# A change to a kernel

A Trainium2 kernel in raw Bass. Each change is traced through the code before it is run; then its result is given, and at the end why.

## The inputs

From the reference program:

~~~python
D_MODEL = 1024
BATCH = 1
SEQ = 256
DEPTH = 1
GLA_HEADS = 4
GLA_DK = 128
GLA_DV = 256
GLA_RANK = 16
GLA_TAU = 16.0
GLA_CHUNK = 64
MOBA_HEADS = 8
MOBA_DH = 64
MOBA_BLOCK = 256
MOBA_TOPK = 3
MOBA_Q_CHUNK = 16
REL_BUCKETS = 32
REL_MAX_DIST = 128
D_FF = 2816
CONV_W = 3
EPS = 1e-6
N_BRANCHES = 2
NEG_INF = -1e30
GLA_QK_W = GLA_HEADS * GLA_DK
GLA_V_W = GLA_HEADS * GLA_DV
MOBA_W = MOBA_HEADS * MOBA_DH
IN_SPLITS = (GLA_QK_W, GLA_QK_W, GLA_V_W, GLA_V_W, GLA_RANK, MOBA_W, MOBA_W, MOBA_W, N_BRANCHES * D_MODEL)
D_IN = 2 * GLA_QK_W + 2 * GLA_V_W + GLA_RANK + 3 * MOBA_W + N_BRANCHES * D_MODEL
D_MIX = D_MODEL
SB_HEADS = 8
SB_HEAD_DIM = 64
SB_WIDTH = SB_HEADS * SB_HEAD_DIM
POOL_WINDOWS = (2, 4, 8, 16)
POOL_GROUPS = len(POOL_WINDOWS)
POOL_WIDTH = D_MIX - SB_WIDTH
POOL_GROUP_DIM = POOL_WIDTH // POOL_GROUPS
IN_PROJ_COLS = 3 * SB_WIDTH + POOL_WIDTH
Q_BLOCK = 128
N_MEM = 256
MEM_HEADS = 4
MEM_HEAD_DIM = D_MODEL // MEM_HEADS
N_EXPERTS = 32
TOP_K = 4
def setup_inputs(seed=0):
    out = dict(first_inputs(seed))
    for name, value in second_inputs(seed + 1).items():
        if name != "x":
            out[name + "_2"] = value
    for name, value in third_inputs(seed + 2).items():
        if name != "x":
            out[name + "_3"] = value
    return out
def setup_inputs(seed=0):
    import zlib
    import numpy as np
    out = dict(_drawn_inputs(seed))
    spreads = {}
    factors = {'g_mem_q_2': 3.033,
     'b_expert_in_2': 5.637,
     'b_expert_out_2': 5.234,
     'l0_ffn1_norm_3': 3.948,
     'l0_a_q_norm_3': 8.0,
     'l0_a_k_norm_3': 8.0,
     'l0_idx_k_norm_3': 4.017,
     'l0_b_q_norm_3': 6.838,
     'l0_b_k_norm_3': 7.09,
     'l0_b_lq1_3': 3.402,
     'l0_b_lk1_3': 4.471,
     'l0_b_subln_3': 5.632,
     'l0_mem_norm_3': 8.0,
     'l0_mem_src_norm_3': 8.0,
     'l0_mem_q_norm_3': 8.0,
     'l0_mem_k_norm_3': 8.0,
     'l0_ffn2_norm_3': 7.668,
     'l1_ffn1_norm_3': 8.0,
     'l1_mix_norm_3': 8.0,
     'l1_c_q_norm_3': 8.0,
     'l1_c_k_norm_3': 8.0,
     'l1_c_rel_bias_3': 2.872,
     'l1_mem_norm_3': 8.0,
     'l1_mem_src_norm_3': 8.0,
     'l1_mem_q_norm_3': 8.0,
     'l1_mem_k_norm_3': 8.0,
     'l1_ffn2_norm_3': 28.255}
    for name, (base, spread) in spreads.items():
        noise = np.random.default_rng([zlib.crc32(name.encode()), seed]).standard_normal(out[name].shape)
        drawn = base * np.exp(spread * noise) if base else spread * noise
        out[name] = jnp.asarray(drawn.astype(out[name].dtype))
    for name, factor in factors.items():
        out[name] = (out[name] * factor).astype(out[name].dtype)
    return out
~~~

## The kernel

This version passes the check below. Parts that the changes do not touch are left out, as marked.

~~~python
import math
from contextlib import ExitStack
import numpy as np
import concourse.bass as bass
from concourse import mybir
F32 = mybir.dt.float32
ALU = mybir.AluOpType
ACT = mybir.ActivationFunctionType
AX_X = mybir.AxisListType.X
P = 128
T = 256
D = 1024
KT = D // P
CH = 4096
SLOTS = 5
PRE_SLOTS = 3
NEG = -1e30
FF = 2816
FT = FF // P
E = 32
LOT = 64
# ... lines 22 to 28 left out
    at, out = 0, {}
# ... lines 30 to 173 left out
        self.filled, self.emptied = filled, emptied
        self.fills, self.of = [0] * 8, {}
    def begin(self, pe, key, bank):
        n = self.fills[bank]
        if n:
            pe.wait_ge(self.emptied[bank], n)
        self.fills[bank] += 1
        self.of[key] = (bank, n)
        return bank
    def skip(self, bank, times):
        self.fills[bank] += times
    def wait_filled(self, eng, key):
        bank, n = self.of[key]
        eng.wait_ge(self.filled[bank], n + 1)
        return bank
    def wait_emptied(self, eng, key):
        bank, n = self.of[key]
        eng.wait_ge(self.emptied[bank], n + 1)
def build(nc, stream, small_d, const_d, onehot_d, x_d, mem2_d, mem3_d, b_down_d, tables_d, out_d):
    n_chunks = stream.shape[0]
    with ExitStack() as ctx:
        def sb(name, cols, parts=P):
            return ctx.enter_context(nc.sbuf_tensor(f"sb_{name}", [parts, cols], F32))
        WEIGHTS = sb("weights", SLOTS * CH + 2 * 1024 + KT * T)
        W = [WEIGHTS[:, s * CH:(s + 1) * CH] for s in range(SLOTS)]
        EX, TR, O = (WEIGHTS[:, SLOTS * CH + a:SLOTS * CH + b] for a, b in ((0, 1024), (1024, 2048), (2048, 4096)))
        X, H, SQ = sb("x", KT * T), sb("h", KT * T), sb("squares", KT * T)
        Q, K, R = sb("q", KT * T), sb("k", KT * T), sb("r", KT * T)
        V = sb("v", 3072)
        A = sb("a", 8192)
        RSTD, RSTD_X, BOTH_GAINS = sb("rstd", T + 2), sb("rstd_x", T), sb("both_gains", 18)
        ST, SM, REV = sb("stats", 64), sb("softmax_stats", 32), sb("reversal", P)
        NUMS = ctx.enter_context(nc.sbuf_tensor("sb_numbers", [P, 1 + 2 * MORE_LOTS], mybir.dt.int32))
        small, const = sb("small", N_SMALL), sb("const", N_CONST)
        PS = [ctx.enter_context(nc.psum_tensor(f"ps{b}", [P, 512], F32)) for b in range(8)]
        sems = {}
        def sem(name):
            if name not in sems:
                sems[name] = ctx.enter_context(nc.semaphore(name))
            return sems[name]
        banks = Banks([sem(f"bank{b}_filled") for b in range(8)], [sem(f"bank{b}_emptied") for b in range(8)])
        loaded = [sem(f"slot{s}_loaded") for s in range(SLOTS)]
        released = sem("chunks_released")
        def S(name, a=0, b=None):
            lo, hi = SMALL[name]
            return small[:, lo + a:hi if b is None else lo + b]
# ... lines 220 to 222 left out
        def tile(buf, i, n=1):
            return buf[:, i * T:(i + n) * T]
# ... lines 225 to 228 left out
        FACTOR, TOKEN_FACTOR = RSTD[:, 0:T], [RSTD[:, T + t:T + t + 1] for t in range(2)]
# ... lines 230 to 250 left out
        def norm_done(eng, name):
            norm_part(eng, name, norm_parts(name) - 1)
# ... lines 253 to 265 left out
        norm(dict(name="n_gla", src=O, n=8, group=2, mat=ones, inv=1 / 256, eps=eps6, gain=gain_of("gla_out"), dst=O))
# ... lines 267 to 271 left out
        norm(dict(name="n_sb", src=O, n=4, group=4, mat=ones, inv=1 / 512, eps=eps5, gain=gain_of("g_sb"), dst=O))
        norm(dict(name="n_pool", src=O[:, 4 * T:], n=4, group=4, mat=ones, inv=1 / 512, eps=eps5,
                  gain=gain_of("g_pool"), dst=O[:, 4 * T:]))
# ... lines 275 to 292 left out
        norm(dict(name="l0_nik", src=R[:, 4 * T:], n=1, group=1, mat=block64, inv=1 / 64, eps=eps6,
                  gain=lambda i: S("idx_k"), dst=R[:, 4 * T:]))
        norm(dict(name="l0_nsub", src=O[:, 4 * T:], n=4, group=1, mat=ones, inv=1 / 128, eps=eps6,
                  gain=gain_of("b_subln", False), dst=O[:, 4 * T:]))
# ... lines 297 to 331 left out
        GLA = dict(EP=A[:, 4096:5120], EN=A[:, 5120:6144], KE=A[:, 6144:7168], KTOK=A[:, 7168:8192],
# ... lines 333 to 343 left out
        SCALED = Q[:, 0:1024]
        STICK = T + P
        def stick(h, kind):
            at = (4 * (h % 2) + kind) * 512
# ... lines 348 to 355 left out
        PAIR = 2 * LOT
# ... lines 357 to 371 left out
        class Lots:
# ... lines 373 to 375 left out
            def sem(self, name):
                return sem(f"{self.tag}_{name}")
            def fill(self, i, bank, k):
                return i * PAIR_FILLS[bank] + (self.base[bank] + k)
            def wait_filled(self, eng, i, fill):
                eng.wait_ge(self.filled[fill[0]], self.fill(i, *fill) + 1)
            def wait_emptied(self, eng, i, fill):
                eng.wait_ge(self.emptied[fill[0]], self.fill(i, *fill) + 1)
# ... lines 384 to 394 left out
        COMBINED = [(Q[:, 0:1024], Q[:, 1024:2048], K[:, 0:1024]), (K[:, 1024:2048], O[:, 0:1024], O[:, 1024:2048])]
        TOKEN_SUMS, KEPT = [V[:, i * 512:(i + 1) * 512] for i in range(4)], [V[:, (8 + i) * T:(9 + i) * T] for i in range(4)]
# ... lines 397 to 400 left out
        BY_FEATURE = {"ka": (K, None), "qb": (Q[:, 4 * T:], 0.125), "kb": (K[:, 4 * T:], None), "ra": (R, None),
                      "u2": (R, None), "k2": (R[:, 4 * T:], None)}
        for l in ("l0", "l1"):
            PROJECTED[l] = [(f"{l}_q", 1), (f"{l}_k", 0), (f"{l}_k", 1), (f"{l}_v", 0), (f"{l}_v", 1)]
            BY_TOKEN[f"{l}_v"] = lambda t: V[:, t * 1024:(t + 1) * 1024]
            BY_FEATURE[f"{l}_q"], BY_FEATURE[f"{l}_k"] = (Q, None), (K, None)
        four = [O[:, 0:1024], O[:, 1024:2048], V[:, 2048:3072], EX[:, :]]
        spare = [W[PRE_SLOTS][:, i * 1024:(i + 1) * 1024] for i in range(4)]
        FOUR_SPARE = {"b1": spare, "b2": spare, "l0": four, "l1": four}
        SUMS_AT = {"b1": W[PRE_SLOTS + 1][:, 0:2048], "b2": W[PRE_SLOTS + 1][:, 0:2048], "l0": A[:, 6144:8192], "l1": R[:, 0:2048]}
        kept_early = [W[PRE_SLOTS + 1][:, 2048 + i * T:2048 + (i + 1) * T] for i in range(4)]
        kept_late = [TR[:, i * T:(i + 1) * T] for i in range(4)]
        PROJECT_KEPT = {"b1": kept_early, "b2": kept_early, "l0": kept_late, "l1": kept_late}
        BY_LOG = ("n_pool", "n_sb", "l0_nq", "l0_nk", "l1_nq", "l1_nk")
        SCALED_BEFORE, n_scaled = {}, 0
        for l in ("b1", "b2", "l0", "l1"):
# ... lines 417 to 420 left out
        def units_scaled(eng, name, n):
            eng.wait_ge(sem("units_scaled"), SCALED_BEFORE[name] + n)
# ... lines 423 to 428 stand in the diff
        DOWN_BANK = {1: 4, 5: 5, 2: 6, 6: 7, 4: 3, 3: 1, 7: 2}
        ACT_SUMS = [R[:, i * 1024:(i + 1) * 1024] for i in range(2)]
        PARTIAL = [V[:, 2048:2560], V[:, 2560:3072]]
        block = ctx.enter_context(nc.Block())
        @block.tensor
        def _(pe):
            chunk = [0]
            pending = [0]
            ring = [0]
# ... lines 438 to 464 left out
            def ring_bank(key):
                b = ring[0] % 4
                ring[0] += 1
                return banks.begin(pe, key, b)
            def fm(name, src, chunks, pairs=False, norm=None, between={}):
                for c in range(chunks):
                    w = next_chunk()
                    for u in range(2):
                        b = ring_bank((name, 2 * c + u))
                        for m in range(2):
                            col = m * 256 + u * P if pairs else (2 * u + m) * P
                            for k in range(KT):
                                if norm and c == u == m == 0 and k % 2 == 0:
                                    norm_part(pe, norm, k // 2)
                                if name == "qa" and c == u == m == 0 and k == 4:
                                    pe.wait_ge(loaded[0], 16)
                                ins = mm(PS[b][:, m * T:(m + 1) * T], w[:, k * 512 + col:k * 512 + col + P],
                                         src[k], k == 0, k == KT - 1)
                        ins.then_inc(banks.filled[b], 1)
                        if u:
                            end_chunk()
                        if 2 * c + u in between:
                            between[2 * c + u]()
# ... lines 488 to 517 left out
            def layer_memory_half(l, n):
                u, second = n // 2, n % 2
# ... lines 520 to 551 left out
            def down(name, src, before={}, between={}, ready=lambda k: None):
# ... lines 553 to 555 left out
                for c in range(-(-n // 4)):
# ... lines 557 to 564 left out
                    for k, m in order:
# ... lines 566 to 572 left out
                        if k in between and m == KT - 1:
                            between[k]()
                    end_chunk()
            def begin_norm(name):
                norm_number[name], squares_number[name] = norm_count[0], squares_count[0]
                squares_count[0] += norm_parts(name)
                if NORMS[name]["dst"] is not None:
                    norm_count[0] += norm_parts(name)
            def late_sums(name):
                b = ring_bank((name, 0))
                pe.wait_ge(sem("squares_summed"), LATE[name] + 1)
                if name == "n_mix":
                    pe.wait_ge(sem("const_loaded"), 16)
                if name != "n_moe":
                    mm(PS[b][:, 0:T], ones, tile(SQ, 0), True, False, True)
                for t in range(2):
                    ins = mm(PS[b][:, T + t:T + t + 1], SQ[:, t * P:(t + 1) * P], ones[:, 0:1],
                             name == "n_moe" and t == 0, True, True)
                ins.then_inc(banks.filled[b], 1)
            def head_sums(name):
                begin_norm(name)
                b = ring_bank((name, 0))
                pe.wait_ge(sem("norm_squares"), squares_number[name] + 2)
                for i in range(4):
                    for t in range(2):
                        ins = mm(PS[b][:, 2 * i + t:2 * i + t + 1], SQ[:, i * T + t * P:i * T + (t + 1) * P],
                                 ones[:, 0:1], True, True, True)
                ins.then_inc(banks.filled[b], 1)
            def source_sums(name):
                begin_norm(name)
                late_sums(name)
            def first_sums(name):
                b = ring_bank((NORMS[name]["first"]["name"], 0))
                for t in range(2):
                    ins = mm(PS[b][:, t * P:(t + 1) * P], ones, R[:, t * P:(t + 1) * P], True, True)
                ins.then_inc(banks.filled[b], 1)
            def sums(name):
# ... lines 610 to 612 left out
                for u in range(-(-groups // 2)):
                    b = ring_bank((name, u))
# ... lines 615 to 694 left out
            def values(name, a, h, probs, ready):
                b = banks.begin(pe, (name, "out", h), 7)
# ... lines 697 to 706 left out
            def seven_products(name, c):
                g = sevens[0]
                sevens[0] += 1
# ... lines 710 to 717 stand in the diff
                    return lambda k, m: w[:, (4 * k_half + k) * 512 + n_half * T + m * P:(4 * k_half + k) * 512 + n_half * T + m * P + P]
# ... lines 719 to 725 stand in the diff
                    for m in range(2):
                        for k in range(4):
# ... lines 728 to 733 stand in the diff
                    pe.wait_ge(sem("tokens_summed"), 4 * token_sets[0])
                pe.wait_ge(sem("combined"), 4 * n_combined + 4)
                product(fifth, combined(t1), summed(s1), begins=True).then_inc(sem("products"), 1)
                product(second, raw(1, 0), tokens(0, 1), begins=True, ends=True).then_inc(banks.filled[second], 1)
                pe.wait_ge(sem("kept"), 3 * g + 1)
                product(common, combined(t2), summed(s2)).then_inc(sem("products"), 1)
                product(fourth, combined(t4), tokens(1, 1), begins=True, ends=True).then_inc(banks.filled[fourth], 1)
                pe.wait_ge(sem("kept"), 3 * g + 2)
                product(fifth, raw(1, 1), summed(s4), ends=True).then_inc(banks.filled[fifth], 1)
                pe.wait_ge(sem("kept"), 3 * g + 3)
                product(common, raw(0, 1), summed(s3), ends=True).then_inc(banks.filled[common], 1)
                end_chunk()
            def project_seven(l, i, between=lambda: None):
# ... lines 747 to 751 left out
                seven_at[name, c], seven_number[name, c] = last_load[0], g
                n_combined = combined_number[name, c] = len(combined_number)
                t1, t2, t4 = project_buffers(l, i)
                s1, s2, s3, s4 = [SUMS_AT[l][:, j * 512:(j + 1) * 512] for j in range(4)]
                common, fifth, second, fourth = [banks.begin(pe, (name, role, c), 4 + j if i % 2 == 0 else 7 - j)
                                                 for j, role in enumerate(("common", "fifth", "second", "fourth"))]
                def raw(k_half, n_half):
                    at = lambda k: (4 * k_half + k) * 512 + n_half * T
# ... lines 760 to 762 left out
                def tokens(t_half, k_half):
                    at = lambda k: (4 * k_half + k) * T + t_half * P
# ... lines 765 to 777 left out
                product(common, raw(0, 0), tokens(0, 0), begins=True).then_inc(sem("products"), 1)
# ... lines 779 to 782 left out
                product(fifth, combined(t1), summed(s1), begins=True).then_inc(sem("products"), 1)
                product(second, raw(1, 0), tokens(0, 1), begins=True, ends=True).then_inc(banks.filled[second], 1)
                pe.wait_ge(sem("kept"), 3 * g + 1)
                product(common, combined(t2), summed(s2)).then_inc(sem("products"), 1)
                product(fourth, combined(t4), tokens(1, 1), begins=True, ends=True).then_inc(banks.filled[fourth], 1)
                pe.wait_ge(sem("kept"), 3 * g + 2)
                product(fifth, raw(1, 1), summed(s4), ends=True).then_inc(banks.filled[fifth], 1)
                between()
                pe.wait_ge(sem("kept"), 3 * g + 3)
                product(common, raw(0, 1), summed(s3), ends=True).then_inc(banks.filled[common], 1)
                end_chunk()
            def down_seven(name, ready):
                for c, tiles_ in enumerate(DOWN_TILES):
# ... lines 796 to 798 left out
                    half_n, first, last = len(tiles_) // 2, c == 0, c == len(DOWN_TILES) - 1
                    pe.wait_ge(sem(ready), tiles_[-1] + 1)
                    t1, t2, t4 = COMBINED[(c + 1) % 2]
                    s1, s2, s3, s4 = [ACT_SUMS[c % 2][:, i * T:(i + 1) * T] for i in range(4)]
                    def raw(k_half, n_half):
                        at = lambda k, m: (k_half * half_n + k) * D + n_half * 512 + m * P
# ... lines 805 to 807 left out
                    def tokens(t_half, k_half):
                        at = lambda k: (tiles_[0] + k_half * half_n + k) * T + t_half * P
# ... lines 810 to 1034 left out
            banks.wait_emptied(pe, ("vb", "common", 0))
# ... lines 1036 to 1038 left out
            pe.wait_ge(sem("gla_out"), 1)
            down("branch_a", tiles(O, 8))
            banks.wait_emptied(pe, ("moba", "out", 3))
# ... lines 1042 to 1050 stand in the diff
            first_sums("n_mix2")
            for i in range(3):
                project_seven("b2", i)
# ... lines 1054 to 1056 left out
            banks.wait_emptied(pe, ("v2", "common", 0))
            for i in range(8 + 2):
                if i < 8:
                    b = banks.begin(pe, ("sb_z", i), 4 + i % 2)
# ... lines 1061 to 1064 left out
                    if i == 0:
                        norm_done(pe, "n_memkv2")
# ... lines 1067 to 1089 left out
            down("w_out2", tiles(O[:, 4 * T:], 4) + tiles(O, 4),
                 ready=lambda k: k % 2 == 0 and norm_part(pe, "n_pool" if k < 4 else "n_sb", k % 4 // 2),
                 between={1: lambda: sums("n_sb")})
# ... lines 1093 to 1149 left out
                def begin(fill):
                    pe.wait_ge(L.emptied[fill[0]], L.fill(i, *fill))
                    return PS[fill[0]]
# ... lines 1153 to 1347 left out
        def _(act):
# ... lines 1349 to 1356 left out
            def copy(key, dst, src=lambda b: PS[b][:, :], func=ACT.Copy, scale=1.0):
                b = banks.wait_filled(act, key)
                act.activation(dst, src(b), func, scale=scale).then_inc(banks.emptied[b], 1)
# ... lines 1360 to 1405 left out
            def late_root(name):
                n = NORMS[name]
                b = banks.wait_filled(act, (name, 0))
                cols = slice(T if name == "n_moe" else 0, T if name == "n_memkv2" else T + 2)
                act.activation(n.get("factors", RSTD)[:, cols], PS[b][:, cols], ACT.Sqrt, bias=n["eps"],
                               scale=n["inv"]).then_inc(banks.emptied[b], 1)
# ... lines 1412 to 1478 left out
                def keep(i, b):
                    act.activation(KEPT[i], PS[b][:, 0:T], ACT.Copy).then_inc(sem("kept"), 1)
# ... lines 1481 to 1492 left out
                    act.wait_ge(sem("products"), 3 * g + 1)
# ... lines 1494 to 1496 left out
                    act.wait_ge(sem("products"), 3 * g + 2)
# ... lines 1498 to 1502 left out
                    act.wait_ge(sem("products"), 3 * g + 3)
# ... lines 1504 to 1509 left out
            def conv_silu(j):
                act.wait_ge(sem("conv_summed"), j + 1)
                act.activation(TR[:, (j % 2) * T:(j % 2 + 1) * T], EX[:, (j % 2) * 512:(j % 2) * 512 + T],
                               ACT.Silu).then_inc(sem("conv_silu"), 1)
            def memory(l, qn, before):
# ... lines 1515 to 1517 left out
                if l != "b2":
                    squares_only(f"{l}_nmq", x_ready(f"{name}_q"))
                    b = banks.wait_filled(act, (f"{l}_nmq", 0))
                    act.activation(RQ, PS[b][:, 0:8], ACT.Sqrt, bias=NORMS[f"{l}_nmq"]["eps"],
                                   scale=1.0).then_inc(banks.emptied[b], 1)
                softmax(name)
            def project_kept(l, i, meanwhile=lambda: None):
# ... lines 1525 to 1527 left out
                kept = PROJECT_KEPT[l]
                def keep(j, b, ins_sem):
                    if name in BY_TOKEN:
                        ins = act.activation(kept[j], PS[b][:, 0:T], ACT.Identity, scale=TOKEN_FACTOR[(0, 1, 0, 1)[j]])
                    else:
                        ins = act.activation(kept[j], PS[b][:, 0:T], ACT.Copy)
                    ins.then_inc(ins_sem, 1)
# ... lines 1535 to 1537 left out
                common, _ = banks.of[name, "common", c]
                fifth, _ = banks.of[name, "fifth", c]
                act.wait_ge(sem("products"), 3 * g + 1)
                last_read("second")
                keep(0, common, sem("kept"))
                act.wait_ge(sem("products"), 3 * g + 2)
                last_read("common")
                keep(1, fifth, sem("kept"))
                meanwhile()
                act.wait_ge(sem("products"), 3 * g + 3)
                last_read("fifth")
                keep(2, common, sem("kept"))
                fourth = banks.wait_filled(act, (name, "fourth", c))
# ... lines 1551 to 1563 left out
            for t in range(2):
                b = banks.wait_filled(act, ("z", t))
                t1 = GLA["T1"][:, t * 512:(t + 1) * 512]
                link(act.activation(t1, PS[b][:, :], ACT.Abs))
                link(act.activation(t1, t1, ACT.Exp, scale=-1.0))
                act.activation(t1, t1, ACT.Ln, bias=1.0).then_inc(sem("gla_softplus"), 1)
# ... lines 1570 to 1572 left out
            for u in range(2):
                b = banks.wait_filled(act, ("cum", u))
                act.activation(GLA["EP"][:, u * 512:(u + 1) * 512], PS[b][:, :], ACT.Exp, scale=1 / 16).then_inc(sem("gla_exp"), 1)
                act.activation(GLA["EN"][:, u * 512:(u + 1) * 512], PS[b][:, :], ACT.Exp, scale=-1 / 16).then_inc(banks.emptied[b], 1)
# ... lines 1577 to 1601 left out
                in_place("ra", R, u, ACT.Silu)
            softmax_pairs("moba")
            for u in range(8):
# ... lines 1605 to 1627 stand in the diff
            late_root("n_mix2")
            first_root("n_mix2")
            token_factors("n_mix2")
            for i in range(3):
                project_kept("b2", i)
            act.add_instruction(mybir.InstLoadActFuncSet(act_func_set_id=6, name=nc.get_next_instruction_name(),
                                                         engine=mybir.EngineType.Activation, ins=[], outs=[]))
            for i in range(8 + 1):
                if i < 8:
                    b = banks.wait_filled(act, ("sb_z", i))
                    t1 = stick(i, 0)
                    if i >= 2:
                        act.wait_ge(sem("sb_w"), i - 1)
                    link(act.activation(t1, PS[b][:, 0:STICK], ACT.Abs))
                    link(act.activation(t1, t1, ACT.Exp, scale=-1.0))
                    act.activation(t1, t1, ACT.Ln, bias=1.0).then_inc(sem("sb_softplus"), 1)
                    if i < 4:
                        copy(("mem2_k", i), tile(K, 2 * i, 2))
# ... lines 1646 to 1667 left out
            for t in range(2):
                act.wait_ge(sem("router_max"), t + 1)
                act.activation(GATE_EXP[:, t * E:(t + 1) * E], LOGIT[:, t * 36:t * 36 + E], ACT.Exp,
                               bias=ST[:, 20 + t:21 + t]).then_inc(sem("router_exp"), 1)
# ... lines 1672 to 1675 left out
            def pair(i, L):
                def copy_of(fill, dst, cols=512):
                    L.wait_filled(act, i, fill)
                    act.activation(dst, PS[fill[0]][:, 0:cols], ACT.Copy).then_inc(L.emptied[fill[0]], 1)
# ... lines 1680 to 1761 left out
        def _(dve):
# ... lines 1763 to 1793 left out
            def late_norm(name, x_part, meanwhile=lambda: None):
                n = NORMS[name]
                def add_squares(part):
                    dve.wait_ge(sem("norm_squares"), squares_number[name] + part + 1)
                    if part:
                        if "first" in n:
                            dve.tensor_tensor(tile(R, 0, 2), tile(R, 0, 2), tile(R, 2 * part, 2), ALU.add)
                        link(dve.tensor_tensor(tile(SQ, 0, 2), tile(SQ, 0, 2), tile(SQ, 2 * part, 2), ALU.add))
                for part in range(4):
                    x_part(part)
                    for i in (2 * part, 2 * part + 1):
                        ins = dve.tensor_scalar(tile(n["dst"], i), tile(n["src"], i), n["gain"](i), None, ALU.mult)
                    ins.then_inc(sem("norm_results"), 1)
                    if part:
                        add_squares(part - 1)
                add_squares(3)
                if "first" in n:
                    dve.tensor_tensor(tile(R, 0), tile(R, 0), tile(R, 1), ALU.add)
                    link(dve.tensor_tensor(tile(SQ, 0), tile(SQ, 0), tile(SQ, 1), ALU.add))
                    dve.scalar_tensor_tensor(out=tile(SQ, 0), in0=tile(R, 0), scalar=n["first"]["then"], in1=tile(SQ, 0),
                                             op0=ALU.mult, op1=ALU.add).then_inc(sem("squares_summed"), 1)
                else:
                    dve.tensor_tensor(tile(SQ, 0), tile(SQ, 0), tile(SQ, 1), ALU.add).then_inc(sem("squares_summed"), 1)
                meanwhile()
                banks.wait_emptied(dve, (name, 0))
                cols = slice(T if name == "n_moe" else 0, T + 2)
                dve.reciprocal(RSTD[:, cols], RSTD[:, cols]).then_inc(sem("factors"), 1)
                dve.wait_ge(sem("factors"), LATE[name] + 1)
            def source_sum(name):
                for part in range(4):
                    dve.wait_ge(sem("norm_squares"), squares_number[name] + part + 1)
                    if part:
                        link(dve.tensor_tensor(tile(SQ, 0, 2), tile(SQ, 0, 2), tile(SQ, 2 * part, 2), ALU.add))
                dve.tensor_tensor(tile(SQ, 0), tile(SQ, 0), tile(SQ, 1), ALU.add).then_inc(sem("squares_summed"), 1)
# ... lines 1828 to 1831 left out
            def source_norm(name, part):
                n = NORMS[name]
                for i in (2 * part, 2 * part + 1):
                    ins = dve.scalar_tensor_tensor(out=tile(n["dst"], i), in0=tile(n["src"], i), scalar=n["gain"](i),
                                                   in1=RSTD_X[:, :], op0=ALU.mult, op1=ALU.mult)
                ins.then_inc(sem("norm_results"), 1)
# ... lines 1838 to 1845 left out
            def x_added_part(name, scale=1.0):
                def part(i):
                    add_part(name, i, scale)
                    banks.wait_emptied(dve, (name, i))
                return part
            def scale_pair(key, dst, scale=None, row=FACTOR):
                b = banks.wait_filled(dve, key)
                halves = lambda ap: ap.rearrange("p (m t) -> p m t", m=2)
                factor = row.unsqueeze(1).broadcast_to([P, 2, T])
                if scale:
                    ins = dve.scalar_tensor_tensor(out=halves(dst), in0=halves(PS[b][:, :]), scalar=scale, in1=factor,
                                                   op0=ALU.mult, op1=ALU.mult)
                else:
                    ins = dve.tensor_tensor(halves(dst), halves(PS[b][:, :]), factor, ALU.mult)
                ins.then_inc(banks.emptied[b], 1)
# ... lines 1861 to 1903 left out
                    fill(p)
            def maxima(b, slot, causal):
# ... lines 1906 to 1913 stand in the diff
                                      (s3, part(0, 0), part(1, 0), ALU.subtract), (s4, part(0, 1), s2, ALU.subtract)):
                    token_steps[0] += 1
                    dve.tensor_tensor(dst, a, b, op).then_inc(done, 1)
                    dve.wait_ge(done, token_steps[0])
            def combine(name, c):
# ... lines 1919 to 1925 stand in the diff
                dve.tensor_tensor(t1, part(0, 1), part(0, 0), ALU.subtract).then_inc(done, 1)
                dve.tensor_tensor(part(0, 1), part(1, 1), part(0, 1), ALU.subtract).then_inc(done, 1)
                dve.wait_ge(done, 4 * g + 1)
                dve.tensor_tensor(t2, part(1, 1), t1, ALU.subtract).then_inc(done, 1)
                dve.wait_ge(done, 4 * g + 3)
                dve.tensor_tensor(t4, part(1, 0), t2, ALU.subtract).then_inc(done, 1)
            def project_combine(l, i):
# ... lines 1933 to 1935 left out
                quarter = lambda k, n: W[slot][:, :].rearrange("p (k n) -> p k n", n=512)[:, 4 * k:4 * k + 4, n * T:(n + 1) * T]
                t1, t2, t4 = [t.rearrange("p (k n) -> p k n", n=T) for t in project_buffers(l, i)]
                done, g, n = sem("combined"), seven_number[name, c], combined_number[name, c]
                dve.tensor_tensor(t1, quarter(0, 1), quarter(0, 0), ALU.subtract).then_inc(done, 1)
                dve.tensor_tensor(quarter(0, 1), quarter(1, 1), quarter(0, 1), ALU.subtract).then_inc(done, 1)
                dve.wait_ge(done, 4 * n + 1)
                if i:
                    dve.wait_ge(sem("products"), 3 * g - 1)
                dve.tensor_tensor(t2, quarter(1, 1), t1, ALU.subtract).then_inc(done, 1)
                dve.wait_ge(done, 4 * n + 3)
                if i:
                    dve.wait_ge(sem("products"), 3 * g)
                dve.tensor_tensor(t4, quarter(1, 0), t2, ALU.subtract).then_inc(done, 1)
            def project_out(l, i):
                name, c = PROJECTED[l][i]
                by_token, kept_at = name in BY_TOKEN, PROJECT_KEPT[l]
                buf, scale = (None, None) if by_token else BY_FEATURE[name]
                g = seven_number[name, c]
                by_tile = lambda ap: ap.rearrange("p (m t) -> p m t", m=2)
                def out(role, kept, t, n):
                    b, _ = banks.of[name, role, c]
                    if by_token:
                        at = c * 512 + n * T
# ... lines 1959 to 1962 left out
                b = banks.wait_filled(dve, (name, "second", c))
                dve.wait_ge(sem("kept"), 3 * g + 1)
                out("second", 0, 0, 0).then_inc(banks.emptied[b], 1)
                b = banks.wait_filled(dve, (name, "fifth", c))
                dve.wait_ge(sem("kept"), 3 * g + 3)
                out("fifth", 2, 0, 1).then_inc(banks.emptied[b], 1)
                b = banks.wait_filled(dve, (name, "common", c))
                banks.wait_emptied(dve, (name, "fourth", c))
                out("common", 3, 1, 0)
                out("common", 1, 1, 1).then_inc(banks.emptied[b], 1)
                banks.wait_emptied(dve, (name, "common", c))
# ... lines 1974 to 1982 left out
            def down_sums(name, c, acts):
                tiles_ = DOWN_TILES[c]
                half_n = len(tiles_) // 2
                slot, nth = seven_at[name, c]
                dve.wait_ge(loaded[slot], 16 * (nth + 1))
                weights = W[slot][:, 0:len(tiles_) * D].rearrange("p (k n) -> p k n", n=D)
                t1, t2, t4 = [t[:, 0:half_n * 512].rearrange("p (k n) -> p k n", n=512) for t in COMBINED[(c + 1) % 2]]
                combine_parts(lambda k, n: weights[:, k * half_n:(k + 1) * half_n, n * 512:(n + 1) * 512], t1, t2, t4,
                              combined_number[name, c])
                dve.wait_ge(sem(acts), tiles_[-1] + 1)
                tokens = A[:, tiles_[0] * T:(tiles_[-1] + 1) * T].rearrange("p (k t) -> p k t", t=T)
                part = lambda t, k: tokens[:, k * half_n:(k + 1) * half_n, t * P:(t + 1) * P]
                s1, s2, s3, s4 = [ACT_SUMS[c % 2][:, i * T:i * T + half_n * P].rearrange("p (k t) -> p k t", t=P) for i in range(4)]
                done = sem("acts_summed")
                for dst, a, b, op in ((s1, part(1, 0), part(1, 1), ALU.add), (s2, s1, part(0, 0), ALU.subtract),
                                      (s3, part(0, 0), part(1, 0), ALU.subtract), (s4, part(0, 1), s2, ALU.subtract)):
                    act_steps[0] += 1
                    dve.tensor_tensor(dst, a, b, op).then_inc(done, 1)
                    dve.wait_ge(done, act_steps[0])
# ... lines 2002 to 2015 left out
                def add(x, term):
                    return dve.scalar_tensor_tensor(out=x, in0=term, scalar=scale, in1=x, op0=ALU.mult, op1=ALU.add)
# ... lines 2018 to 2052 left out
                def add(key, kept, dst, t):
                    b, _ = banks.of[key]
                    return dve.tensor_tensor(by_tile(dst)[:, :, t * P:(t + 1) * P], by_tile(PS[b][:, 0:T]), by_tile(kept), ALU.add)
# ... lines 2056 to 2065 left out
                    dve.wait_ge(sem("kept"), 3 * g + 1)
                    add((name, "second", c), KEPT[0], gates, 0).then_inc(banks.emptied[b], 1)
                    b = banks.wait_filled(dve, (name, "fifth", c))
                    dve.wait_ge(sem("kept"), 3 * g + 3)
# ... lines 2070 to 2117 left out
            for t in range(2):
                b, _ = banks.of[("z", t)]
# ... lines 2120 to 2141 left out
            at = GLA["AT"].rearrange("p (n i) -> p n i", i=P)
# ... lines 2143 to 2165 left out
            for i in range(4, 7):
                project_combine("b1", i + 1)
                project_out("b1", i)
            norm_out("n_gla")
            project_out("b1", 7)
            dve.wait_ge(sem("ra_act"), 4)
            norm_done(dve, "n_gla")
# ... lines 2173 to 2175 left out
            for name, g in (("branch_a", 0), ("branch_b", 1)):
                for i in range(4):
# ... lines 2178 to 2180 left out
                    dve.tensor_tensor(gate, gate, PS[b][:, :], ALU.mult).then_inc(banks.emptied[b], 1)
                    if g:
                        banks.wait_emptied(dve, ("branch_a", i))
# ... lines 2184 to 2229 stand in the diff
            src = R[:, 0:4 * T]
            g4 = lambda ap: ap.rearrange("p (g t) -> p g t", t=T)
            bufs = [POOLED, POOL_B]
            for i in range(4):
                sh = 1 << i
                dst = bufs[i % 2]
                s4, d4 = g4(src), g4(dst)
                dve.tensor_copy(d4[:, :, 0:sh], s4[:, :, 0:sh])
                if i:
                    dve.tensor_copy(d4[:, 0:i, sh:], s4[:, 0:i, sh:])
                link(dve.tensor_tensor(d4[:, i:4, sh:], s4[:, i:4, sh:], s4[:, i:4, 0:T - sh], ALU.add))
# ... lines 2241 to 2248 left out
            for i in range(8 + 2):
                if i < 8:
# ... lines 2251 to 2254 left out
                    t1, ls = stick(i, 0), stick(i, 1)
# ... lines 2256 to 2258 left out
                    dve.tensor_tensor(t1, PS[b][:, 0:STICK], sp, ALU.subtract).then_inc(banks.emptied[b], 1)
# ... lines 2260 to 2668 left out
~~~

## The check

Each version is built for the chip and then run in the instruction-level simulator with its race detector on. The run must end, and the outputs must be finite and agree with the reference within bounds. A version can fail by a data race, a semaphore race, a deadlock, NaN or inf, wrong values, a read of memory that it has not written, or a refusal by the build. The simulator fills memory that was never written with NaN and refuses most reads of bytes that still belong to an earlier tile. The race detector takes semaphore waits and drains, with what follows from them, as order. Queue order serves between TensorE's matmuls and transposes, except in the row-tile case below; on another engine it does not order a compute instruction's write after an earlier compute instruction's read, whatever the distance. It also counts as data races, when nothing orders them, two engines on one PSUM bank and 32-partition quadrant, reads included; two matmuls from different row tiles of one tiling mode into one bank and quadrant; and two Pool instructions in which different Q7 cores both read or both write the same 16 partitions, the cores being counted from each operand's start partition. A wait on an engine's compute instruction covers its earlier compute instructions. Most reads of SBUF or PSUM bytes last written under another tensor's name are refused, padding included.

## Change 1, to the kernel above

~~~diff
--- before.py
+++ after.py
@@ -423,6 +423,13 @@
         def project_buffers(l, i):
             return [FOUR_SPARE[l][(3 * i + j) % 4] for j in range(3)]
         BY_SEVEN = FT // 2
+        SEVEN_BUFFERS, SEVEN_SUMS, SEVEN_KEPT, SEVEN_TOKENS = {}, {}, {}, {}
+        for l, n in (("l0", 1), ("l0", 2), ("l1", 1), ("l1", 2)):
+            name = f"{l}_ffn{n}"
+            SEVEN_BUFFERS[name], SEVEN_SUMS[name], SEVEN_KEPT[name], SEVEN_TOKENS[name] = COMBINED, TOKEN_SUMS, KEPT, H
+        SEVEN_BUFFERS["conv"] = [(spare[0], spare[1], spare[2]), (spare[3], W[PRE_SLOTS + 1][:, 3072:4096], K[:, 0:1024])]
+        SEVEN_SUMS["conv"] = [W[PRE_SLOTS + 1][:, i * 512:(i + 1) * 512] for i in range(4)]
+        SEVEN_KEPT["conv"], SEVEN_TOKENS["conv"] = kept_early, V[:, 0:2048]
         seven_at, seven_number, combined_number = {}, {}, {}
         DOWN_TILES = [range(4 * c, 4 * c + 4) for c in range(4)] + [range(16, 18), range(18, 22)]
         DOWNS = ["w_down", "l0_ffn1_down", "l0_ffn2_down", "l1_ffn1_down", "l1_ffn2_down"]
@@ -710,8 +717,9 @@
                 w = next_chunk()
                 seven_at[name, c], seven_number[name, c] = last_load[0], g
                 n_combined = combined_number[name, c] = len(combined_number)
-                t1, t2, t4 = COMBINED[c % 2]
-                s1, s2, s3, s4 = TOKEN_SUMS
+                t1, t2, t4 = SEVEN_BUFFERS[name][c % 2]
+                s1, s2, s3, s4 = SEVEN_SUMS[name]
+                source = SEVEN_TOKENS[name]
                 common, second, fifth, fourth = [banks.begin(pe, (name, part, c), 4 * (c % 2) + i)
                                                  for i, part in enumerate(("common", "second", "fifth", "fourth"))]
                 def raw(k_half, n_half):
@@ -719,7 +727,7 @@
                 def combined(t):
                     return lambda k, m: t[:, k * T + m * P:k * T + m * P + P]
                 def tokens(t_half, k_half):
-                    return lambda k: H[:, (4 * k_half + k) * T + t_half * P:(4 * k_half + k) * T + t_half * P + P]
+                    return lambda k: source[:, (4 * k_half + k) * T + t_half * P:(4 * k_half + k) * T + t_half * P + P]
                 def summed(s):
                     return lambda k: s[:, k * P:(k + 1) * P]
                 def product(b, weights, moving, begins=False, ends=False):
@@ -728,6 +736,8 @@
                             ins = mm(PS[b][:, m * P:(m + 1) * P], weights(k, m), moving(k), begins and m == k == 0,
                                      ends and k == 3, True)
                     return ins
+                if (name, c) == ("conv", 1):
+                    pe.wait_ge(sem("tokens_scaled"), 1)
                 product(common, raw(0, 0), tokens(0, 0), begins=True).then_inc(sem("products"), 1)
                 if c == 1:
                     token_sets[0] += 1
@@ -1042,9 +1052,12 @@
             down("branch_b", tiles(Q, 4))
             down("w_out", tiles(GATES, 8), ready=lambda k: pe.wait_ge(sem("mixed"), k // 2 + 1))
             begin_norm("n_ffn")
-            fm("conv", h, FT // 2, pairs=True, norm="n_ffn",
-               between={0: lambda: late_sums("n_ffn"), 6: lambda: source_sums("n_memkv2"),
-                        12: lambda: source_sums("n_mem3")})
+            fm("conv", h, 1, pairs=True, norm="n_ffn", between={0: lambda: late_sums("n_ffn")})
+            for c in range(1, BY_SEVEN):
+                seven_products("conv", c)
+                if c in (3, 7):
+                    ring[0] += (3 - ring[0]) % 4
+                    source_sums({3: "n_memkv2", 7: "n_mem3"}[c])
             down_seven("w_down", "conv_act")
             begin_norm("n_mix2")
             fm("q2", h, 1, norm="n_mix2", between={0: lambda: late_sums("n_mix2")})
@@ -1605,23 +1618,43 @@
                 in_place("gates", GATES, u, ACT.Sigmoid)
             squares_only("n_ffn", x_ready("w_out"))
             late_root("n_ffn")
-            for j in range(FT):
-                if j in (3, 9):
-                    name = {3: "n_memkv2", 9: "n_mem3"}[j]
+            def conv_own(c):
+                for j in (2 * c, 2 * c + 1):
+                    if c:
+                        banks.wait_emptied(act, ("conv", "common", c))
+                        act.wait_ge(sem("conv_act"), j - 1)
+                    else:
+                        banks.wait_emptied(act, ("conv", j))
+                    for m in range(2):
+                        at, ch = (j % 2) * 512 + m * T, m * FT + j
+                        act.activation(EX[:, at:at + T], SCALED[:, at:at + T], ACT.Identity, bias=S("conv_b", ch, ch + 1),
+                                       scale=S("conv_w2", ch, ch + 1)).then_inc(sem("conv_own"), 1)
+            kept = SEVEN_KEPT["conv"]
+            for c in range(1, BY_SEVEN):
+                g = seven_number["conv", c]
+                common, _ = banks.of["conv", "common", c]
+                fifth, _ = banks.of["conv", "fifth", c]
+                def keep(i, b):
+                    act.activation(kept[i], PS[b][:, 0:T], ACT.Copy).then_inc(sem("kept"), 1)
+                act.wait_ge(sem("products"), 3 * g + 1)
+                if c > 1:
+                    banks.wait_emptied(act, ("conv", "second", c - 1))
+                keep(0, common)
+                conv_own(c - 1)
+                act.wait_ge(sem("products"), 3 * g + 2)
+                keep(1, fifth)
+                act.wait_ge(sem("products"), 3 * g + 3)
+                keep(2, common)
+                copy(("conv", "fourth", c), kept[3], lambda b: PS[b][:, 0:T])
+                conv_silu(2 * c - 2)
+                conv_silu(2 * c - 1)
+                if c in (2, 6):
+                    name = {2: "n_memkv2", 6: "n_mem3"}[c]
                     squares_only(name, lambda eng, part: eng.wait_ge(sem(f"{name}_loaded"), 16))
-                if j in (7, 13):
-                    late_root({7: "n_memkv2", 13: "n_mem3"}[j])
-                banks.wait_emptied(act, ("conv", j))
-                if j >= 2:
-                    act.wait_ge(sem("conv_act"), j - 1)
-                for m in range(2):
-                    c = m * FT + j
-                    act.activation(EX[:, (j % 2) * 512 + m * T:(j % 2) * 512 + (m + 1) * T],
-                                   SCALED[:, (j % 2) * 512 + m * T:(j % 2) * 512 + (m + 1) * T],
-                                   ACT.Identity, bias=S("conv_b", c, c + 1), scale=S("conv_w2", c, c + 1)
-                                   ).then_inc(sem("conv_own"), 1)
-                if j >= 1:
-                    conv_silu(j - 1)
+                if c in (4, 8):
+                    late_root({4: "n_memkv2", 8: "n_mem3"}[c])
+            conv_own(BY_SEVEN - 1)
+            conv_silu(FT - 2)
             conv_silu(FT - 1)
             copy(("w_down", 1), PARTIAL[0])
             squares_only("n_mix2", x_ready("w_down"))
@@ -1906,8 +1939,8 @@
                 for t in range(2):
                     ins = dve.tensor_reduce(stat("max", slot)[:, t:t + 1], PS[b][:, keys(causal, t)], AX_X, ALU.max)
                 link(ins)
-            def sum_tokens(sums_=TOKEN_SUMS):
-                part = lambda t, k: H[:, :].rearrange("p (k t) -> p k t", t=T)[:, 4 * k:4 * k + 4, t * P:(t + 1) * P]
+            def sum_tokens(sums_=TOKEN_SUMS, source=H):
+                part = lambda t, k: source[:, :].rearrange("p (k t) -> p k t", t=T)[:, 4 * k:4 * k + 4, t * P:(t + 1) * P]
                 s1, s2, s3, s4 = [s.rearrange("p (k t) -> p k t", t=P) for s in sums_]
                 done = sem("tokens_summed")
                 for dst, a, b, op in ((s1, part(1, 0), part(1, 1), ALU.add), (s2, s1, part(0, 0), ALU.subtract),
@@ -1919,7 +1952,7 @@
                 slot, nth = seven_at[name, c]
                 dve.wait_ge(loaded[slot], 16 * (nth + 1))
                 part = lambda k, n: W[slot][:, :].rearrange("p (k n) -> p k n", n=512)[:, 4 * k:4 * k + 4, n * T:(n + 1) * T]
-                t1, t2, t4 = [t.rearrange("p (k n) -> p k n", n=T) for t in COMBINED[c % 2]]
+                t1, t2, t4 = [t.rearrange("p (k n) -> p k n", n=T) for t in SEVEN_BUFFERS[name][c % 2]]
                 combine_parts(part, t1, t2, t4, combined_number[name, c])
             def combine_parts(part, t1, t2, t4, g):
                 done = sem("combined")
@@ -2184,46 +2217,81 @@
                         banks.wait_emptied(dve, ("branch_b", i))
                         dve.tensor_tensor(tile(GATES, 2 * i, 2), tile(GATES, 2 * i, 2), gate, ALU.add
                                           ).then_inc(sem("mixed"), 1)
-            def convolve(j):
+            def taps(j):
                 dve.wait_ge(sem("conv_own"), 2 * j + 2)
                 e = EX[:, (j % 2) * 512:(j % 2) * 512 + 512]
                 u = SCALED[:, (j % 2) * 512:(j % 2) * 512 + 512]
-                for k, s in ((1, 1), (0, 2)):
+                for k, sh in ((1, 1), (0, 2)):
                     for m in range(2):
                         c = m * FT + j
-                        last = dve.scalar_tensor_tensor(out=e[:, m * T + s:(m + 1) * T], in0=u[:, m * T:(m + 1) * T - s],
-                                                        scalar=S(f"conv_w{k}", c, c + 1), in1=e[:, m * T + s:(m + 1) * T],
+                        last = dve.scalar_tensor_tensor(out=e[:, m * T + sh:(m + 1) * T], in0=u[:, m * T:(m + 1) * T - sh],
+                                                        scalar=S(f"conv_w{k}", c, c + 1), in1=e[:, m * T + sh:(m + 1) * T],
                                                         op0=ALU.mult, op1=ALU.add)
                         if m == 1 and k == 1:
                             link(last)
                 last.then_inc(sem("conv_summed"), 1)
+            def gated(j):
+                dve.wait_ge(sem("conv_summed"), j + 1)
                 dve.wait_ge(sem("conv_silu"), j + 1)
+                e = EX[:, (j % 2) * 512:(j % 2) * 512 + 512]
                 dve.tensor_tensor(tile(A, j), TR[:, (j % 2) * T:(j % 2 + 1) * T], e[:, T:2 * T], ALU.mult
                                   ).then_inc(sem("conv_act"), 1)
-            late_norm("n_ffn", x_added_part("w_out"))
-            for j in range(FT + 1):
-                if j < FT:
-                    if j >= 2:
-                        dve.wait_ge(sem("conv_act"), j - 1)
-                    scale_pair(("conv", j), SCALED[:, (j % 2) * 512:(j % 2) * 512 + 512])
-                if j in (5, 11):
-                    source_sum({5: "n_memkv2", 11: "n_mem3"}[j])
-                if j == 8:
+            def conv_results(c):
+                if c == 0:
+                    for j in range(2):
+                        scale_pair(("conv", j), SCALED[:, j * 512:(j + 1) * 512])
+                    return
+                g, kept = seven_number["conv", c], SEVEN_KEPT["conv"]
+                units = SCALED.rearrange("p (j m t) -> p j m t", j=2, m=2)
+                by_tile = lambda ap: ap.rearrange("p (m t) -> p m t", m=2)
+                def add(part, i, m, t):
+                    b, _ = banks.of["conv", part, c]
+                    return dve.tensor_tensor(units[:, :, m, t * P:(t + 1) * P], by_tile(PS[b][:, 0:T]), by_tile(kept[i]), ALU.add)
+                b = banks.wait_filled(dve, ("conv", "second", c))
+                dve.wait_ge(sem("kept"), 3 * g + 1)
+                add("second", 0, 0, 0).then_inc(banks.emptied[b], 1)
+                b = banks.wait_filled(dve, ("conv", "fifth", c))
+                dve.wait_ge(sem("kept"), 3 * g + 3)
+                add("fifth", 2, 1, 0).then_inc(banks.emptied[b], 1)
+                b = banks.wait_filled(dve, ("conv", "common", c))
+                banks.wait_emptied(dve, ("conv", "fourth", c))
+                add("common", 3, 0, 1)
+                add("common", 1, 1, 1).then_inc(banks.emptied[b], 1)
+            def first_conv():
+                norm_done(dve, "n_ffn")
+                combine("conv", 1)
+            late_norm("n_ffn", x_added_part("w_out"), first_conv)
+            for i in range(4):
+                ins = dve.tensor_tensor(V[:, i * 512:(i + 1) * 512].rearrange("p (m t) -> p m t", m=2),
+                                        tile(H, 2 * i, 2).rearrange("p (m t) -> p m t", m=2),
+                                        FACTOR.unsqueeze(1).broadcast_to([P, 2, T]), ALU.mult)
+            ins.then_inc(sem("tokens_scaled"), 1)
+            dve.wait_ge(sem("tokens_scaled"), 1)
+            sum_tokens(SEVEN_SUMS["conv"], V[:, 0:2048])
+            for c in range(BY_SEVEN):
+                conv_results(c)
+                if c + 2 < BY_SEVEN:
+                    combine("conv", c + 2)
+                elif c + 2 == BY_SEVEN:
+                    down_sums("w_down", 0, "conv_act")
+                taps(2 * c)
+                taps(2 * c + 1)
+                gated(2 * c)
+                gated(2 * c + 1)
+                if c in (2, 6):
+                    source_sum({2: "n_memkv2", 6: "n_mem3"}[c])
+                if c == 4:
                     source_factors("n_memkv2", RSTD_X[:, :])
-                if 9 <= j <= 12:
-                    source_norm("n_memkv2", j - 9)
-                if j == 14:
+                if 5 <= c <= 8:
+                    source_norm("n_memkv2", c - 5)
+                if c == 8:
                     source_factors("n_mem3", RSTD_M)
-                if j == FT - 5:
-                    down_sums("w_down", 0, "conv_act")
-                if j:
-                    convolve(j - 1)
             down_rest("w_down", "conv_act")
             late_norm("n_mix2", seven_added("w_down"), lambda: first_projected("b2", "n_mix2"))
             scale_units("q2", Q, range(2), 0.125)
             project_combine("b2", 1)
+            project_out("b2", 0)
             first_norm("n_mix2")
-            project_out("b2", 0)
             project_combine("b2", 2)
             project_out("b2", 1)
             units_scaled(dve, "u2", 2)
~~~

### Trace

1. Hunks in order.
 - Tables: SEVEN_BUFFERS, SEVEN_SUMS, SEVEN_KEPT and SEVEN_TOKENS. For conv they name `W[3]` quarters, `W[4]` columns 0:2048 (sums), 2048:3072 (kept), 3072:4096 (a t2), `K[:, 0:1024]` and `V[:, 0:2048]`.
 - `seven_products`: takes its buffers from the tables. For conv c=1 it waits on `tokens_scaled`.
 - PE stream: `fm("conv")` shrinks to one chunk, then `seven_products("conv", c)` runs for c=1..10, with `source_sums` after c=3 and c=7 on a ring bank moved to 3.
 - ACT: `conv_own`, keeps of three partial products per chunk, squares at c=2 and 6, `late_root` at c=4 and 8.
 - DVE: `sum_tokens` and `combine` take the new buffers. `convolve` splits into `taps` and `gated`. `conv_results` replaces `scale_pair` for c≥1, the factor moves into V, and source sums, factors and norms move to new trips. `down_sums` moves to c=9.
 - The tail swaps `project_out("b2", 0)` and `first_norm("n_mix2")`.

2. New buffers. Are two chunks kept apart? Odd c uses `spare[3]`, `W[4][3072:4096]` and `K[0:1024]`; even c uses `spare[0..2]`. `combine("conv", c + 2)` is issued after `conv_results(c)`, which waits for common, second, fifth and fourth of chunk c. The last product of chunk c is `product(common, raw(0, 1), summed(s3), ends=True)`, so PE's reads of t1, t2 and t4 are over. Separate in time. The sums (0:2048), kept tiles (2048:3072) and t2 (3072:4096) of `W[4]` do not overlap. Whether the load stream still leaves slots 3 and 4 idle here rests on lines left out; b1 before and b2 after use the same areas.

3. Tokens. Each of four DVE instructions multiplies two H tiles by FACTOR into V. The last increments `tokens_scaled`, and a wait on it covers the earlier three. DVE waits before `sum_tokens`; PE waits for 1 at c=1. `pe.wait_ge(sem("tokens_summed"), 4 * token_sets[0])` follows at c=1 and holds the summed operands. The raw reads of V have a writer and a wait.

4. Start of the pipeline. `first_conv` runs `combine("conv", 1)` inside `late_norm`, before the root's results are taken. PE's chunk 1 takes banks 4*(1%2)+i = 4, 5, 6, 7. ACT trip 1 waits for `products` at 3g+1, keeps common, then `conv_own(0)` waits for units 0 and 1 to be emptied by DVE's `conv_results(0)`. DVE reaches that after `sum_tokens` and needs nothing from ACT trip 1 first. It starts.

5. Trips 1 to 3. PE c=2 takes banks 0, 1, 2, 3 and c=3 takes 4 to 7. Chunk 3 needs `combine("conv", 3)`, issued in DVE trip 1 after `conv_results(1)`; that same call empties second, fifth and common of chunk 1, and ACT's copy empties fourth. DVE's `taps(4)` in trip 2 waits for `conv_own` at 2*4+2 = 10. ACT issues those in trip 3 through `conv_own(2)`, after `products` 3g+1 of chunk 3, which PE can supply. `gated(4)` and `gated(5)` need `conv_silu(4)` and `conv_silu(5)`, issued late in ACT trip 3. DVE then runs `source_sum("n_memkv2")`, whose squares ACT issued at the end of trip 2. No circle so far.

6. PE after c=3. `ring[0] += (3 - ring[0]) % 4` makes `ring[0] % 4` equal 3 whatever its earlier value. `source_sums("n_memkv2")` then calls `late_sums`, whose `ring_bank` calls `banks.begin(pe, key, 3)`. It waits for every earlier fill of bank 3 to be emptied. The latest is conv fourth of c=2, emptied by ACT's copy in trip 2. `squares_summed` arrives from step 5. The sums complete and `filled[3]` is incremented. Bank 3 now has one more fill outstanding; call the total n.

7. Who empties that fill, and when? Its only reader that increments `emptied` is `late_root("n_memkv2")` on ACT, with `.then_inc(banks.emptied[b], 1)`. The diff places it in `if c in (4, 8): late_root({4: "n_memkv2", 8: "n_mem3"}[c])`, at the end of ACT's trip 4. DVE's `source_factors`, at c=4, is not what supplies `late_root`'s increment.

8. What PE needs before chunk 4. `seven_products("conv", 4)` opens all four banks in one list before any product: 4*(4%2)+i gives 0, 1, 2, 3, and fourth is bank 3. `begin` reads `n = self.fills[bank]` and issues `pe.wait_ge(self.emptied[bank], n)`, with n counting the `n_memkv2` sums. So PE cannot issue `product(common, raw(0, 0), ...)` of chunk 4 until `late_root("n_memkv2")` has run.

9. What ACT needs before `late_root`. Trip 4 begins with `act.wait_ge(sem("products"), 3 * g + 1)` for chunk 4's g. Chunk 3 leaves the semaphore at 3g: three increments per seven (common, fifth, common). Only PE's first product of chunk 4 raises it to 3g+1. Could an increment elsewhere do so? The g numbering follows PE's own order, and the next seven is chunk 4, so none exists. The `conv_own(3)`, keeps, fourth copy and silus that precede `late_root` also stand behind this wait.

10. Does anything else break the circle? DVE trip 3 finishes `conv_results(3)` and `combine("conv", 5)` at the most, then `taps(6)` waits for `conv_own` at 14, which ACT issues in trip 4. DVE never writes `emptied[3]` for the source sums. Each fill of bank 3 has one emptying increment, so there is no surplus to cover the missing one. The removed version ran `late_root` as its own step in a stream of ring units; the new one hides it behind a product that its own bank holds back.

11. c=7 repeats the shape: `n_mem3` sums go to bank 3, chunk 8 opens bank 3, and `late_root("n_mem3")` stands at the end of ACT trip 8. It is never reached.

12. Remaining places. `combined` counts rise in the same order on PE and DVE, conv 1 to 10 and then w_down. `down_sums` at c=9 needs four `conv_act`, long met. The source norm parts at c=5..8 are 0 to 3. In the tail, `project_out("b2", 0)` before `first_norm` depends on bodies left out. No earlier race appears in the printed lines.

13. Weighing. The wait in step 8 and the wait in step 9 hold each other on every schedule: PE for `emptied[3]`, ACT for `products`, DVE behind ACT. Nothing ranked above it is visible before chunk 4. The forecast is that the kernel stops with PE at the opening of conv chunk 4.

Verdict before the run: it deadlocks (chance of passing: 3 in 100).

### Result

The version deadlocked.

~~~text
DeadlockException: Deadlock detected!
simulate(): machine quiescent with 48 timeline(s) still parked — deadlock:
  core 0 I-10788: parked on SemWait { wait: SyncWait { sync_type: semaphore, id: 144, ant_name: Some("products"), wait_mode: sem_ge_imm, wait_value: Some(34), wait_reg: None }, receive_overhead_ns: 4 }
  core 0 I-13244: parked on SemWait { wait: SyncWait { sync_type: semaphore, id: 201, ant_name: Some("conv_own"), wait_mode: sem_ge_imm, wait_value: Some(14), wait_reg: None }, receive_overhead_ns: 7 }
  core 0 I-1374: parked on SemWait { wait: SyncWait { sync_type: semaphore, id: 111, ant_name: Some("bank3_emptied"), wait_mode: sem_ge_imm, wait_value: Some(13), wait_reg: None }, receive_overhead_ns: 29 }
[cut]
~~~

## Trying a fix

Steps 7 to 9 found this, and step 11 its repeat: `products` 34 is ACT's 3*11+1 for conv chunk 4, `bank3_emptied` 13 is PE's opening of it, `conv_own` 14 is DVE's `taps(6)`. The message is cut. Both `late_root` calls must end the preceding ACT trips, 3 and 7.

~~~diff
--- before.py
+++ after.py
@@ -1652,6 +1652,6 @@
                     name = {2: "n_memkv2", 6: "n_mem3"}[c]
                     squares_only(name, lambda eng, part: eng.wait_ge(sem(f"{name}_loaded"), 16))
-                if c in (4, 8):
-                    late_root({4: "n_memkv2", 8: "n_mem3"}[c])
+                if c in (3, 7):
+                    late_root({3: "n_memkv2", 7: "n_mem3"}[c])
             conv_own(BY_SEVEN - 1)
             conv_silu(FT - 2)
~~~

At the end of ACT trip 3, `conv_silu(5)` is issued, so DVE finishes `gated(5)` and `source_sum`, PE fills bank 3, and `late_root` empties it before chunk 4 opens. Trip 7 does the same for `n_mem3`. No count changes. The remaining risk is a second fault behind the first: the idle slots 3 and 4, the use of V, and the swapped `first_norm` all rest on left-out lines. Passing is more likely than not. Chance of passing: 66 in 100.

The patched version passed the check.

The run confirms the cure, on the simulator, not on a chip: `late_root` now empties bank 3 before trips 4 and 8 wait for `products`. What it gives up is that ACT waits for the sums at the end of trips 3 and 7. "must end the preceding ACT trips" is too strong: sums in one of banks 4 to 7, which chunks 4 and 8 leave alone, would break the circle too.

## Why change 1 failed

`begin` states the rule: a bank is reopened only after its last fill is emptied, so the emptying must not stand behind the work that reopens it. Before the change, `late_root` ran ahead of the wait for `("conv", 7)`, and units 7 to 9 took the other three ring banks first. These are real semaphore waits, so a chip would hang too; the Trainium skill's page on debugging hangs names unsatisfiable waits as a cause.

The trace in hindsight. The forecast was right, and steps 7 to 9 decided it. Step 10's account of DVE also agrees with the message. Step 2's idle slots 3 and 4 and step 12's tail order and `w_down` counts rested on left-out lines; the failing run stopped before it could settle the later ones, and the patched version passed with them unchanged. Step 11's repeat at chunk 8 was not reached in the failing run; the same two lines of the patch mend it. No second fault showed.

To carry over. When a job takes a PSUM bank that later work reopens, find the instruction that empties it and check that neither it nor anything ahead of it on its engine's queue waits, directly or through another engine, for work that stands behind the reopening of that bank.
